# A change to a kernel

A Trainium2 kernel in raw Bass. Each change is traced through the code before it is run; then its result is given, and at the end why.

## The inputs

From the reference program:

~~~python
D_MODEL = 1024
BATCH = 1
SEQ = 256
DEPTH = 2
CTX_LEN = 256
GRID_W = 64
N_DIR = 2
N_BRANCH = 3
BRANCH_WIDTH = 512
RMS_EPS = 1e-6
NEG_INF = -1e30
RWKV_HEAD = 64
RWKV_HEADS = BRANCH_WIDTH // RWKV_HEAD
RWKV_DECAY_LORA = 64
RWKV_A_LORA = 64
RWKV_V_LORA = 32
RWKV_G_LORA = 128
RWKV_LNX_EPS = 64e-5
NA_HEAD = 64
NA_HEADS = BRANCH_WIDTH // NA_HEAD
NA_WIN_R = 8
NA_WIN_C = 16
NA_QC = 16
NA_BAND = NA_QC + NA_WIN_C
NA_NCB = GRID_W // NA_QC
MLSTM_HEADS = 4
MLSTM_DQK = 64
MLSTM_DV = BRANCH_WIDTH // MLSTM_HEADS
MLSTM_CHUNK = 64
GATE_CAP = 15.0
ROPE_ROT = MLSTM_DQK // 4
ROPE_BASE = 10000.0
N_EXPERTS = 64
TOP_K = 8
N_GROUPS = 8
TOPK_GROUPS = 4
D_EXPERT = 128
D_SHARED = 256
ROUTED_SCALE = 2.5
RWKV_COLS = 3 * BRANCH_WIDTH + N_DIR * RWKV_DECAY_LORA + N_DIR * RWKV_A_LORA + RWKV_G_LORA
NA_COLS = 3 * BRANCH_WIDTH
MLSTM_QK = MLSTM_HEADS * MLSTM_DQK
MLSTM_COLS = 2 * MLSTM_QK + 2 * BRANCH_WIDTH + 2 * N_DIR * MLSTM_HEADS
GATE_COLS = N_BRANCH * D_MODEL
~~~

The reference program's inputs, by name, type and shape:

~~~text
x: float32 [1, 256, 1024]
c: float32 [1, 1024]
ctx: float32 [1, 256, 1024]
c_ctx: float32 [1024]
w_ada: float32 [2, 1024, 6144]
b_ada: float32 [2, 6144]
norm1_g: float32 [2, 1024]
norm2_g: float32 [2, 1024]
w_in: float32 [2, 1024, 8080]
rw_mu: float32 [2, 1920]
rw_w0: float32 [2, 2, 512]
rw_w2: float32 [2, 2, 64, 512]
rw_a0: float32 [2, 2, 512]
rw_a2: float32 [2, 2, 64, 512]
rw_k_k: float32 [2, 512]
rw_k_a: float32 [2, 512]
rw_r_k: float32 [2, 8, 64]
rw_g2: float32 [2, 128, 512]
rw_lnx_g: float32 [2, 512]
rw_lnx_b: float32 [2, 512]
rw_v0: float32 [1, 512]
rw_v1: float32 [1, 512, 32]
rw_v2: float32 [1, 32, 512]
na_qn_g: float32 [2, 64]
na_kn_g: float32 [2, 64]
na_rpb: float32 [2, 8, 15, 31]
ml_i_bias: float32 [2, 2, 4]
ml_f_bias: float32 [2, 2, 4]
ml_norm_g: float32 [2, 512]
w_branch: float32 [2, 3, 512, 1024]
w_out: float32 [2, 1024, 1024]
moe_router: float32 [2, 1024, 64]
moe_bias: float32 [2, 64]
moe_w_gate: float32 [2, 64, 1024, 128]
moe_w_up: float32 [2, 64, 1024, 128]
moe_w_down: float32 [2, 64, 128, 1024]
sh_w_gate: float32 [2, 1024, 256]
sh_w_up: float32 [2, 1024, 256]
sh_w_down: float32 [2, 256, 1024]
~~~

## The kernel

This version passes the check below. Parts that the changes do not touch are left out, as marked.

~~~python
from contextlib import ExitStack
import numpy as np
import concourse.bass as bass
from concourse import mybir
F32 = mybir.dt.float32
U32 = mybir.dt.uint32
ALU = mybir.AluOpType
ACT = mybir.ActivationFunctionType
AX = mybir.AxisListType
P = 128
D = 1024
KD = D // P
SEQ = 256
CTX = 256
T = CTX + SEQ
DEPTH = 2
C = 512
KC = C // P
GRID_W = 64
HD = 64
HEADS = C // HD
L = 64
# ... lines 23 to 26 left out
E_ROUTED = 64
# ... lines 28 to 43 left out
DECAY = float(np.exp(-0.5))
LEVELS = (1, 2, 4, 8, 16, 32)
R_T, K_T, V_T, WD_T, AD_T, GD_T, GATE_T = 0, 4, 8, 12, 13, 14, 15
NQ_T, NK_T, MQ_T, MK_T, MO_T = 0, 4, 8, 10, 12
PAR = {}
def _par_layout():
    at = 0
# ... lines 51 to 59 left out
    at = 0
# ... lines 61 to 69 left out
def constants():
    c = np.zeros((P, NCST), np.float32)
    def put(name, a):
        at, n = CST[name]
# ... lines 74 to 76 left out
    half = np.arange(P) // HD
# ... lines 78 to 82 left out
    inv = (np.float32(10000.0) ** (-np.arange(16, dtype=np.float32) / np.float32(16))).astype(np.float32)
# ... lines 84 to 116 left out
class Signal:
    def __init__(self, sem, base=0):
        self.sem = sem
        self.base = base
    def at(self, n):
        return self.base + n
    def advance(self, n):
        self.base += n
# ... lines 125 to 142 left out
    def cst(self, name, rows=P):
        at, n = CST[name]
        return self.cst_sb[0:rows, at:at + n]
    def par(self, l, name, rows=P):
        at, n = PAR[name]
# ... lines 148 to 153 left out
    at, g = {2: (1, "n1"), 3: (1, "n1"), 8: (4, "n2"), 9: (4, "n2")}[b]
    for s in range(2):
        last = dve.scalar_tensor_tensor(
            out=k.mod[:, l, s, b * 4:(b + 1) * 4], in0=k.mod[:, l, s, b * 4:(b + 1) * 4], scalar=1.0,
            in1=k.par(l, g)[:, b * 4 - at * KD:(b + 1) * 4 - at * KD], op0=ALU.add, op1=ALU.mult)
# ... lines 159 to 176 left out
        last = pe.matmul(out, k.gate_ring[:, v % k.slots, c], h[:, c], start=c == 0, stop=c == KD - 1)
# ... lines 178 to 190 left out
def stage_start(nc, k, x, h, pr):
# ... lines 192 to 197 left out
    with ExitStack() as ctx:
# ... lines 199 to 205 left out
        ps = ctx.enter_context(nc.psum_tensor("mod_ps", [P, 2, 512], F32))
# ... lines 207 to 209 left out
        with nc.Block(no_gpsimd_drain=True) as block:
# ... lines 211 to 251 left out
                    pe.transpose(psT[:, j, 0:P], row[:, j % 2], k.cst("ident")).then_inc(turned.sem, 1)
# ... lines 253 to 263 left out
            def _(dve):
# ... lines 265 to 272 left out
                for b in range(ADA_FIRST):
                    dve.wait_ge(turned.sem, turned.at(b + 1))
# ... lines 275 to 292 left out
        def sb(name, shape):
            return ctx.enter_context(nc.sbuf_tensor(f"rt_{name}{l}", shape, F32))
# ... lines 295 to 301 left out
        self.bank = self.psT[:].rearrange("p s (q c) n -> p (s q) (c n)", q=2)
# ... lines 303 to 307 left out
def stage_norm(nc, k, l, x, h, t0, rt, xg, more_xg, sw):
# ... lines 309 to 314 left out
    M = len(segments) * E_ROUTED
    psScore, psBias = rt.bank[:, 1, 0:N], rt.bank[:, 0, 0:1]
    BY_DVE = 2
    with ExitStack() as ctx:
# ... lines 319 to 322 left out
        ps = ctx.enter_context(nc.psum_tensor(f"norm_ps{l}", [P, 512], F32))
# ... lines 324 to 329 left out
        with nc.Block(no_gpsimd_drain=True) as block:
            @block.sync
            def _(sp):
# ... lines 333 to 336 left out
                sp.dma_start(xg[:, 1:], xg[:, 0:1].broadcast_to([P, ROWS_AHEAD[l] - 3, D])).then_inc(k.cleared.sem, 16)
                sp.dma_start(more_xg, xg[:, 0:1].broadcast_to([P, 2, D])).then_inc(k.cleared.sem, 16)
            @block.scalar
            def _(act):
# ... lines 341 to 346 left out
                act.activation(rstd[:, t0:T], rstd[:, t0:T], ACT.Exp, scale=-0.5).then_inc(root_done.sem, 1)
# ... lines 348 to 416 left out
def stage_projection(nc, k, l, h, pr, pn, vna, vml):
    NBLK, NB = 10, 6
# ... lines 419 to 427 left out
    with ExitStack() as ctx:
        ps = ctx.enter_context(nc.psum_tensor(f"win_ps{l}", [P, NB, 512], F32))
        psA = ctx.enter_context(nc.psum_tensor(f"win_psA{l}", [P, 512], F32))
# ... lines 431 to 436 left out
        with nc.Block(no_gpsimd_drain=True) as block:
# ... lines 438 to 457 left out
            def _(pe):
# ... lines 459 to 469 left out
                def turn(a):
# ... lines 471 to 473 left out
                    pe.transpose(psT[:, 0:P], row[:, a % 2], k.cst("ident")).then_inc(ada_turned.sem, 1)
# ... lines 475 to 499 left out
            def _(act):
                def row_out(a):
# ... lines 502 to 504 left out
                    act.activation(row[:, a % 2], psA[:, 0:P], ACT.Copy).then_inc(ada_out.sem, 1)
                for n in range(4 * NBLK):
                    act.wait_ge(tile_done.sem, tile_done.at(n + 1))
                    if n < 36:
                        dst = (pr if n < 16 else pn if n < 32 else vna)[:, n % (16 if n < 32 else 4), first(n):T]
                        act.activation(dst, ps[:, n % NB, first(n):T], ACT.Copy).then_inc(tile_out.sem, 1)
                    else:
                        act.activation(vml[:, n % 4, :, 0:P], ps[:, n % NB].rearrange("p (h v) -> p h v", h=ML_HEADS),
                                       ACT.Copy).then_inc(tile_out.sem, 1)
# ... lines 514 to 518 left out
            def _(dve):
# ... lines 520 to 522 left out
                if NA:
# ... lines 524 to 526 left out
                    dve.memset(psA[:], 0.0).then_inc(zeroed.sem, 1)
# ... lines 528 to 581 left out
def stage_projection_by_seven(nc, k, l, h, pr, pn, vna, vml):
    NBLK, NB = 10, 8
# ... lines 584 to 599 left out
    first_of, pair_of, ends, bank = [], [], [], 0
# ... lines 601 to 610 left out
    with ExitStack() as ctx:
        def sb(name, shape):
            return ctx.enter_context(nc.sbuf_tensor(f"win_{name}{l}", shape, F32))
        ps = ctx.enter_context(nc.psum_tensor(f"win_ps{l}", [P, NB, 512], F32))
# ... lines 615 to 643 left out
        with nc.Block(no_gpsimd_drain=True) as block:
# ... lines 645 to 683 left out
            def _(act):
                for u, (pair, j, m) in enumerate(units):
                    q, n = first_of[u], 4 * j + m
                    act.wait_ge(done.sem, done.at(q + 1))
                    if pair:
                        if pair_of[u] >= 2:
                            act.wait_ge(taken.sem, taken.at(pair_of[u] - 1))
                        act.activation(p1[:, pair_of[u] % 2], ps[:, q % NB, 0:256], ACT.Copy).then_inc(act_out.sem, 1)
# ... lines 692 to 754 left out
def stage_attention(nc, k, l, pn, vna, h1):
# ... lines 756 to 758 left out
    NU = len(units)
# ... lines 760 to 770 left out
    with ExitStack() as ctx:
        def sb(name, shape):
            return ctx.enter_context(nc.sbuf_tensor(f"na_{name}{l}", shape, F32))
# ... lines 774 to 790 left out
        if NF:
            psG = ctx.enter_context(nc.psum_tensor(f"na_psG{l}", [P, T - c0], F32))
# ... lines 793 to 795 left out
        with nc.Block(no_gpsimd_drain=True) as block:
# ... lines 797 to 811 left out
            def _(act):
                for i in range(NP):
                    act.activation(ksq[:, i], pn[:, NK_T + i], ACT.Square).then_inc(sq_done.sem, 1)
# ... lines 815 to 821 left out
                for i in range(NP):
                    act.wait_ge(logged.sem, logged.at(i + 1))
                    act.activation(rk[:, i], rk[:, i], ACT.Exp, scale=-0.5).then_inc(rk_done.sem, 1)
                act.wait_ge(logged.sem, logged.at(NP + 1))
                act.activation(rq[:, qt0:4], rq[:, qt0:4], ACT.Exp, scale=-0.5).then_inc(rq_done.sem, 1)
# ... lines 827 to 832 left out
                def turned_out(v):
                    for e in range(2):
# ... lines 835 to 838 left out
                        act.activation(pt[:, e, 0:n], psT[:, e, 0:n], ACT.Copy).then_inc(pt_out.sem, 1)
# ... lines 840 to 859 left out
            def _(dve):
# ... lines 861 to 873 left out
                def scores_out(v):
# ... lines 875 to 878 left out
                    for e in range(2):
                        bank, scale = 2 * (v % 2) + e, rq[:, qt, 2 * hp + e:2 * hp + e + 1]
# ... lines 881 to 981 left out
def stage_mlstm(nc, k, l, pr, pn, vml, h1):
# ... lines 983 to 993 left out
    with ExitStack() as ctx:
        def sb(name, shape):
            return ctx.enter_context(nc.sbuf_tensor(f"ml_{name}{l}", shape, F32))
# ... lines 997 to 1020 left out
        psA = pp("psA", [P, 3, 512])
# ... lines 1022 to 1041 left out
        with nc.Block(no_gpsimd_drain=True) as block:
# ... lines 1043 to 1061 left out
            def _(act):
# ... lines 1063 to 1086 left out
                for u, (h, d) in enumerate(units):
# ... lines 1088 to 1100 left out
                    act.activation(bs[:, d, c0:T], psB[:, c0:T], ACT.Copy).then_inc(bs_done.sem, 1)
# ... lines 1102 to 1125 left out
            def _(dve):
# ... lines 1127 to 1153 left out
                def argue(u):
                    h, d = units[u]
                    dve.wait_ge(bs_done.sem, bs_done.at(u + 1))
                    dve.tensor_tensor(arg[:, d, c0:T].rearrange("p (j n) -> p j n", n=P),
                                      bs[:, d, c0:T].rearrange("p (j n) -> p j n", n=P),
                                      tri[:, d].unsqueeze(1).broadcast_to([P, NQ, P]), ALU.add).then_inc(arg_done.sem, 1)
# ... lines 1160 to 1212 left out
            def _(pe):
# ... lines 1214 to 1226 left out
                for i in range(6):
                    src = g[:, i * P:(i + 1) * P] if i < 4 else gc[:, (i - 4) * P:(i - 3) * P]
# ... lines 1229 to 1286 left out
def stage_rwkv_features(nc, k, l, pr, pn, sg, aa, kk, ka, g, h):
# ... lines 1288 to 1299 left out
    NT = len(order)
# ... lines 1301 to 1311 left out
    with ExitStack() as ctx:
        def sb(name, shape):
            return ctx.enter_context(nc.sbuf_tensor(f"rf_{name}{l}", shape, F32))
# ... lines 1315 to 1327 left out
        ps = ctx.enter_context(nc.psum_tensor(f"rf_ps{l}", [P, 4, 512], F32))
        psK = ctx.enter_context(nc.psum_tensor(f"rf_psK{l}", [P, 2, 512], F32))
        psG = ctx.enter_context(nc.psum_tensor(f"rf_psG{l}", [P, 2, 512], F32))
# ... lines 1331 to 1337 left out
        with nc.Block(no_gpsimd_drain=True) as block:
            @block.sync
            def _(sp):
# ... lines 1341 to 1346 left out
                else:
                    sp.wait_ge(shifted.sem, shifted.at(VS + KC))
                    sp.dma_start(k.d_vf, pr[:, V_T:V_T + KC]).then_inc(vf_moved.sem, 16)
# ... lines 1350 to 1359 left out
            def _(act):
# ... lines 1361 to 1403 left out
                for c in range(KC):
                    act.wait_ge(klogged.sem, klogged.at(c + 1))
                    act.activation(sq[:, c], sq[:, c], ACT.Exp, scale=-0.5).then_inc(kroot_done.sem, 1)
# ... lines 1407 to 1415 left out
            def _(dve):
# ... lines 1417 to 1445 left out
                def sums(n):
# ... lines 1447 to 1497 left out
            def _(pe):
# ... lines 1499 to 1512 left out
                for n, (kind, d, c) in enumerate(jobs):
# ... lines 1514 to 1523 left out
                    if kind in "wa":
                        src, wt = (pr[:, WD_T], w2) if kind == "w" else (pr[:, AD_T], a2)
# ... lines 1526 to 1530 left out
                    elif kind == "v1":
                        pe.wait_ge(shifted.sem, shifted.at(VS + KC))
                        for i in range(KC):
                            last = pe.matmul(ps[0:32, n % 4], v1[:, i], pr[:, V_T + i], start=i == 0, stop=i == KC - 1)
# ... lines 1535 to 1540 left out
        for x, n in zip((w_in, mix_done, sum_done, own_done, shifted, act_done, lora_done, lora_out, vf_moved, kk_raw,
                         ksq_done, ksum_done, kclamped, klogged, kroot_done, kk_done, ka_done, saved),
                        (16, 1, NT, NT, NT, 2, len(jobs), G, 16, KC, KC, KC, KC, KC, KC, KC, KC, 32)):
            x.advance(n)
        end_ahead(k, NF)
# ... lines 1546 to 1552 stand in the diff
    NCH = SEQ // L
    NST = T // L
    NV = T // P
    late = l == DEPTH - 1
    outs = range(NCH if late else 0, NST)
    with ExitStack() as ctx:
        def sb(name, shape):
            return [ctx.enter_context(nc.sbuf_tensor(f"sc_{name}{l}{d}", shape, F32)) for d in range(2)]
# ... lines 1561 to 1567 stand in the diff
        room = h[:].rearrange("p c t -> p (c t)").rearrange("p (b d o c n) -> p b d o c n", b=2, d=2, o=2, c=KC)
# ... lines 1569 to 1589 stand in the diff
        psS = [half(d, 2, 1) for d in range(2)]
        psY = [half(d, 3, 0) for d in range(2)]
        def chunk(d, n):
            seg, i = n // NCH, n % NCH
            return seg * NCH + (i if d == 0 else NCH - 1 - i)
        def columns(d, n):
            return slice(chunk(d, n) * L, (chunk(d, n) + 1) * L)
        def w(eng, d, name, n, count=1):
            s = sem[d][name]
            eng.wait_ge(s.sem, s.at(count + (n - (outs.start if name == "rows" else 0)) * per_step[name]))
        def y_read(n):
            return 1 + len(range(outs.start, max(n, outs.start)))
        eye = k.cst("eye").unsqueeze(1).broadcast_to([P, KC, L])
        with nc.Block(no_gpsimd_drain=True) as block:
            @block.scalar
            def _(act):
                def exponentials(d, n):
                    if n:
# ... lines 1608 to 1634 stand in the diff
                def step(n):
                    for m in range(1, 5):
                        for d in range(2):
                            copied(d, n, m)
# ... lines 1639 to 1643 left out
                                token_major(d, n)
                    if n + 2 < NST:
                        exponentials(0, n + 2)
                    for d in range(2):
# ... lines 1648 to 1654 stand in the diff
                        if n in outs:
                            w(act, d, "rows", n)
                            act.activation(y[:, d, :, chunk(d, n), 0:L], psY[d], ACT.Copy
                                           ).then_inc(sem[d]["yout"].sem, 1)
                        if n + 1 < NST:
# ... lines 1660 to 1662 left out
                for j in range(NV):
                    values(j)
                for d in range(2):
                    copied(d, 0, 0)
                for n in range(NST):
                    step(n)
                act.wait_ge(bonus_done.sem, bonus_done.at(1))
            def operands(eng, d, n):
                col = columns(d, n)
                w(eng, d, "exps", n)
                eng.tensor_tensor(bb[d][:], kk[:, :, col], aa[:, d, :, col], ALU.mult)
                eng.tensor_tensor(kd[d][:], ka[:, :, col], aa[:, d, :, col], ALU.mult)
                eng.drain()
                eng.tensor_tensor(kd[d][:], kd[d][:], pr[:, K_T:K_T + KC, col], ALU.add)
# ... lines 1677 to 1684 stand in the diff
                for b in range(2):
# ... lines 1686 to 1696 stand in the diff
                    f = j // NCH * NCH + max(j % NCH, NCH - 1 - j % NCH)
                    for d in range(2):
                        w(pool, d, "queries", f)
                    col = slice(j * L, (j + 1) * L)
# ... lines 1701 to 1709 left out
                    pool.tensor_tensor(both, both, k.par(l, "rk").unsqueeze(2).broadcast_to([P, KC, L]), ALU.mult)
                    pool.drain()
                    pool.tensor_tensor(kk[:, :, col], both, pr[:, R_T:R_T + KC, col], ALU.mult)
# ... lines 1713 to 1722 left out
            def _(dve):
                for d in range(2):
                    dve.memset(S[d][:], 0.0).then_inc(sem[d]["state"].sem, 1)
                    dve.memset(k.scratch[:, d:d + 1], 0.0).then_inc(sem[d]["yout"].sem, 1)
                dve.drain()
                def level_mask(d, m):
                    lev = k.cst(f"lev{d}").rearrange("p (m n) -> p m n", m=6)[:, m]
# ... lines 1730 to 1743 stand in the diff
                def inverse(d, n):
                    w(dve, d, "nn", n, 6)
                    dve.tensor_tensor(NT[d][:].rearrange("p (b c) n -> p b c n", b=2), psI[d],
                                      eye.rearrange("p (b c) n -> p b c n", b=2), ALU.add).then_inc(sem[d]["inv"].sem, 1)
                def masks(d, n):
                    if n < 2:
                        dve.wait_ge(filled.sem, filled.at(n + 1))
                    w(dve, d, "mats", n)
                    kept = k.cst(f"mra{d}").unsqueeze(1).broadcast_to([P, KC, P]).bitcast(U32)
                    for o in range(2):
                        last = dve.copy_predicated(M[n % 2][d][:, o], kept, psA[d][:, o])
                    last.then_inc(sem[d]["masked"].sem, 1)
                def add_products(d, n):
                    w(dve, d, "s", n)
                    dve.tensor_tensor(S2[d][:], S[d][:], psS[d], ALU.add)
# ... lines 1759 to 1765 stand in the diff
                        for d in range(2):
                            factor(d, n, m + 1)
                        if n + 1 < NST:
                            (rows_query if m % 2 else key_query)((m - 1) // 2, n + 1)
# ... lines 1770 to 1786 stand in the diff
                    operands(dve, d, 0)
                dve.wait_ge(filled.sem, filled.at(1))
                for d in range(2):
                    first_factor(d, 0)
                    masks(d, 0)
                for d in range(2):
                    factor(d, 0, 1)
                for n in range(NST):
                    step(n)
            @block.tensor
            def _(pe):
                heads = [(h, h // 2, (h % 2) * HD) for h in range(HEADS)]
                def values(j):
# ... lines 1800 to 1806 stand in the diff
                    w(pe, d, "feats", n)
                    if n:
# ... lines 1809 to 1820 stand in the diff
                    w(pe, d, "xi", n, m + 1)
                    if m:
                        w(pe, d, "wtout", n, m)
                    else:
                        w(pe, d, "masked", n)
# ... lines 1826 to 1835 stand in the diff
                            pe.matmul(psW[d][to:to + HD, hp], wt, x, start=True, stop=True)
                    def backward(hp, out):
                        for r in (0, HD):
                            to, wt, x = operands_of(hp, r)
                            last = pe.matmul(out[to:to + HD], x, wt, start=True, stop=True)
                        return last
                    if m < 5:
# ... lines 1843 to 1851 stand in the diff
                    else:
                        for hp in range(KC // 2):
                            for b in range(2):
                                last = backward(hp + b * KC // 2, psI[d][:, b, hp])
                    last.then_inc(sem[d]["nn"].sem, 1)
                def between(d, n, m):
# ... lines 1858 to 1860 left out
                    elif m == 1:
                        w(pe, d, "state", n)
                        pe.wait_ge(sem[d]["yout"].sem, sem[d]["yout"].at(y_read(n)))
                        for h, hp, r in heads:
                            pe.matmul(psR[d][r:r + HD, hp], ra[n % 2][d][r:r + HD, hp, 1], S[d][r:r + HD, hp],
                                      start=hp == 0, stop=False)
                    elif m == 2:
# ... lines 1868 to 1905 stand in the diff
                def rows_of_state(d, n):
                    if n in outs:
                        for h, hp, r in heads:
                            last = pe.matmul(psY[d][r:r + HD, hp], S[d][r:r + HD, hp], ra[n % 2][d][r:r + HD, hp, 0],
                                             start=False, stop=hp == KC - 1)
                        last.then_inc(sem[d]["rows"].sem, 1)
                def step(n):
# ... lines 1913 to 1921 stand in the diff
                        rows_of_chunk(d, n)
                    for d in range(2):
                        if n + 1 < NST:
                            level(d, n + 1, 0)
                        else:
                            rows_of_state(d, n)
                values(0)
                values(1)
                for d in range(2):
                    matrices(d, 0)
                values(2)
                values(3)
                for d in range(2):
                    level(d, 0, 0)
                for n in range(NST):
                    step(n)
        for d in range(2):
            for n in names:
                if n == "yout":
# ... lines 1941 to 1948 stand in the diff
        filled.advance(2)
def stage_rwkv_readout(nc, k, l, pr, bonus, g, y, h, late_gates):
    (y_sum, mean_ps, cen, sq_done, var_ps, logged, root_done, bon_ps, bon_out, scaled, affine, out_done, h_in) = k.signals(
        "ro_ysum", "ro_mean", "ro_centred", "ro_sq", "ro_var", "ro_log", "ro_root", "ro_bonus", "ro_bonus_out", "ro_scaled",
# ... lines 1953 to 1955 left out
    def rows(d, c):
        return y[:, d, c, t0 // L:T // L, 0:L]
    def blocks(t):
        return t.rearrange("p (n l) -> p n l", l=L)
    with ExitStack() as ctx:
        def sb(name, n):
            return ctx.enter_context(nc.sbuf_tensor(f"ro_{name}{l}", [P, n, N], F32))
# ... lines 1963 to 1966 left out
        psV = ctx.enter_context(nc.psum_tensor(f"ro_psV{l}", [P, KC, 512], F32))
        psB = ctx.enter_context(nc.psum_tensor(f"ro_psB{l}", [P, 2, 512], F32))
        with nc.Block(no_gpsimd_drain=True) as block:
# ... lines 1970 to 1975 left out
            def _(dve):
# ... lines 1977 to 1982 left out
                for c in range(KC):
                    dve.wait_ge(bon_ps.sem, bon_ps.at(c + 1))
                    dve.tensor_tensor(t1[:, c], psB[:, c % 2, 0:N], pr[:, V_T + c, t0:T], ALU.mult).then_inc(bon_out.sem, 1)
# ... lines 1986 to 1996 left out
            def _(act):
# ... lines 1998 to 2004 left out
                for c in range(KC):
                    act.wait_ge(logged.sem, logged.at(c + 1))
                    act.activation(root[:, c], root[:, c], ACT.Exp, scale=-0.5).then_inc(root_done.sem, 1)
# ... lines 2008 to 2014 left out
            def _(pe):
# ... lines 2016 to 2028 left out
                for c in range(KC):
                    pe.wait_ge(sq_done.sem, sq_done.at(c + 1))
                    pe.matmul(psV[:, c, 0:N], k.cst("blk"), sq[:, c], start=True, stop=True).then_inc(var_ps.sem, 1)
# ... lines 2032 to 2041 left out
def stage_merge(nc, k, l, pr, pn, x, h, late_gates, t0, x_source):
# ... lines 2043 to 2047 left out
    NG, NB = 3 * KD, 3 * KC
# ... lines 2049 to 2052 left out
    with ExitStack() as ctx:
# ... lines 2054 to 2058 left out
        psG = ctx.enter_context(nc.psum_tensor(f"mg_psG{l}", [P, 3, 512], F32))
        psY = ctx.enter_context(nc.psum_tensor(f"mg_psY{l}", [P, 3, 512], F32))
# ... lines 2061 to 2174 left out
def stage_moe(nc, k, l, x, t0, gj, ring, h, rt, xg, more_y):
# ... lines 2176 to 2178 left out
    NH, NP, NU, UNITS = expert_units(l)
# ... lines 2180 to 2190 left out
    (table, ht_late, rows_clear, waited, turned, xt_out, xg_done, xs_done, xa_done, flipped, flip_out, y_done, out0, out1, next_list,
     next_ps, next_out) = k.signals("xp_table", "ht_late", "xp_clear", "xp_waited", "xp_turned", "xp_xt", "xp_gu", "xp_sig", "xp_act", "xp_flip",
                          "xp_flip_out", "xp_y", "xp_out0", "xp_out1", "xp_next", "xp_next_ps", "xp_next_out", fresh=True)
    with ExitStack() as ctx:
        def sb(name, shape, dt=F32):
            return ctx.enter_context(nc.sbuf_tensor(f"rt_{name}{l}", shape, dt))
# ... lines 2197 to 2203 left out
        tok = sb("tok", [P, NU], U32)
# ... lines 2205 to 2242 left out
        psT, bank = rt.psT, rt.bank
        psG = ctx.enter_context(nc.psum_tensor(f"xp_psG{l}", [P, 2, 512], F32))
        psY = ctx.enter_context(nc.psum_tensor(f"xp_psY{l}", [P, 2, 512], F32))
# ... lines 2246 to 2253 left out
        psU = (psG, psY)
# ... lines 2255 to 2273 left out
        with nc.Block(no_gpsimd_drain=True) as block:
# ... lines 2275 to 2301 left out
            def _(pool):
                pool.memset(k.scratch[:, 0:1], 0.0).then_inc(y_done.sem, NU)
                pool.memset(k.scratch[:, 1:2], 0.0).then_inc(turned.sem, AHEAD)
# ... lines 2305 to 2317 left out
                def gather(r, u):
                    pool.wait_ge(turned.sem, rows_free(r, u))
# ... lines 2320 to 2348 left out
            def _(pe):
                for tt in range(NTT):
                    half = rt.halves[tt * P // CTX]
# ... lines 2352 to 2421 left out
                with pe.Fori(0, R) as r:
                    def turn(u):
# ... lines 2424 to 2428 left out
                        last.then_inc(turned.sem, 1)
# ... lines 2430 to 2443 left out
                    def flip(u):
# ... lines 2445 to 2447 left out
                        pe.transpose(psG[:, u % 2, 2 * P:3 * P], a[:, u % 2], k.cst("ident")).then_inc(flipped.sem, 1)
# ... lines 2449 to 2477 left out
            def _(act):
# ... lines 2479 to 2482 left out
                for tt in range(NTT):
                    for q in range(2):
# ... lines 2485 to 2487 left out
                        act.activation(ht[:, tt % 2, q * 4:q * 4 + 4], psH[:, q], ACT.Copy).then_inc(ht_out.sem, 1)
                for j in range(2):
                    act.wait_ge(gu_done.sem, gu_done.at(j + 1))
                    act.activation(sgs[:, j, 0:N], psU[j][:, 0, 0:N], ACT.Sigmoid).then_inc(sig_done.sem, 1)
                act.wait_ge(order_out.sem, order_out.at(1))
                R = loops(act)
                with act.Fori(0, R) as r:
                    def tokens_out(u):
                        act.wait_ge(turned.sem, n_at(r, u) + AHEAD + 1)
# ... lines 2497 to 2505 left out
                    def rows_out(u):
                        act.wait_ge(y_done.sem, n_at(r, u) + NU + 1)
                        act.wait_ge(stored[u % OUT].sem, out_free(r, u))
                        act.activation(y_rows[u % OUT][:, 0:512], psY[:, 0], ACT.Copy).then_inc(out0.sem, 1)
# ... lines 2510 to 2519 left out
            def _(dve):
# ... lines 2521 to 2585 left out
                dve.tensor_scalar(dg[:], k.cst("ident", NE)[:, 0:NE], key[0:NE], None, ALU.mult).then_inc(keyed.sem, 1)
# ... lines 2587 to 2626 left out
                dve.tensor_scalar(tok[:], dst[:], 3, None, ALU.logical_shift_right).then_inc(table.sem, 1)
# ... lines 2628 to 2663 left out
                with dve.Fori(0, R) as r:
# ... lines 2665 to 2704 left out
                    dve.tensor_scalar(tok[:], nxt[:], 3, None, ALU.logical_shift_right).then_inc(table.sem, 1)
# ... lines 2706 to 2710 left out
def stage_combine(nc, k, l, x, t0, gj, h=None, pr=None):
# ... lines 2712 to 2720 left out
    diag_done, summed, mixed, turned, x_done, out_done = k.signals(
# ... lines 2722 to 2727 left out
    with ExitStack() as ctx:
# ... lines 2729 to 2740 left out
        ps = ctx.enter_context(nc.psum_tensor(f"cb_ps{l}", [P, 2, KD, P], F32))
        d_y = k.d_y.rearrange("(t p g j) n -> t g p j n", p=P, g=NG, j=PER)
        with nc.Block(no_gpsimd_drain=True) as block:
# ... lines 2744 to 2763 left out
            if norm:
                @block.scalar
                def _(act):
# ... lines 2767 to 2775 left out
                    def modulate(tt, end):
                        act.wait_ge(scaled.sem, scaled.at(tt + 1))
                        s = tt * P // CTX
                        for c in range(end):
                            last = act.activation(h[:, c, tt * P:(tt + 1) * P], tmp[:, tt % 2, c], ACT.Identity,
                                                  scale=k.mod[:, l + 1, s, KD + c:KD + c + 1],
# ... lines 2782 to 2794 left out
            def _(dve):
# ... lines 2796 to 2811 left out
                def residual(tt):
                    dve.wait_ge(turned.sem, turned.at(tt + 1))
# ... lines 2814 to 2823 left out
                        dve.tensor_scalar(diag[:, tt * NP + i], k.cst("ident"), gj[:, n:n + 1], None, ALU.mult
                                          ).then_inc(diag_done.sem, 1)
                for tt in range(NTT):
                    for i, j in enumerate(BY_DVE):
# ... lines 2828 to 2831 left out
                        if i == 0:
                            if tt >= 2:
                                dve.wait_ge(turned.sem, turned.at(tt - 1))
# ... lines 2835 to 2854 left out
            def _(pe):
# ... lines 2856 to 2862 left out
                for tt in range(NTT):
# ... lines 2864 to 2877 left out
                    last.then_inc(turned.sem, 1)
# ... lines 2879 to 2890 left out
def hybrid_backbone_kernel(nc, d):
# ... lines 2892 to 2901 left out
    with ExitStack() as top:
# ... lines 2903 to 2913 left out
        pn = keep("pn", [P, 16, T])
        x = pn[:, NK_T:NK_T + KD]
        gj = [keep(f"gj{l}", [P, (T if l < DEPTH - 1 else CTX) // P * TOP_K]) for l in range(DEPTH)]
        for l in range(DEPTH):
            t0 = 0 if l < DEPTH - 1 else CTX
            with ExitStack() as lay:
                pr = lay.enter_context(nc.sbuf_tensor(f"pr{l}", [P, 16, T], F32))
# ... lines 2921 to 2969 left out
def layout(i):
# ... lines 2971 to 2974 left out
    def wt(w, cols=None):
# ... lines 2976 to 3047 left out
~~~

## The check

Each version is built for the chip and then run in the instruction-level simulator with its race detector on. The run must end, and the outputs must be finite and agree with the reference within bounds. A version can fail by a data race, a semaphore race, a deadlock, NaN or inf, wrong values, a read of memory that it has not written, or a refusal by the build. The simulator fills memory that was never written with NaN and refuses most reads of bytes that still belong to an earlier tile.

## Change 1, to the kernel above

~~~diff
--- before.py
+++ after.py
@@ -1546,7 +1546,7 @@
 def stage_rwkv_scan(nc, k, l, pr, pn, sg, aa, kk, ka, y, h):
     names = ("exps", "feats", "queries", "mats", "turned", "masked", "tok", "xi", "across", "nn", "wtout", "inv", "r",
              "rout", "u", "uout", "s", "rows", "yout", "state")
-    per_step = dict(exps=1, feats=1, queries=1, mats=1, turned=1, masked=1, tok=1, xi=6, across=5, nn=6, wtout=5, inv=1,
+    per_step = dict(exps=1, feats=1, queries=1, mats=1, turned=1, masked=1, tok=1, xi=6, across=4, nn=6, wtout=5, inv=1,
                     r=1, rout=1, u=1, uout=1, s=1, rows=1, yout=1, state=1)
     sem = [dict(zip(names, k.signals(*[f"scan{d}_{n}" for n in names]))) for d in range(2)]
     bonus_done, values_ps, values_out, filled = k.signals("scan_bonus", "scan_values_ps", "scan_values_out", "scan_filled")
@@ -1561,7 +1561,8 @@
         bb = sb("bb", [P, KC, L])
         kd = sb("kd", [P, KC, L])
         S2 = sb("S2", [P, KC, L])
-        ex = sb("ex", [P, 3, KC, L])
+        rise = sb("rise", [P, KC, L])
+        fall = [sb(f"fall{b}", [P, KC, L + 1]) for b in range(3)]
         ra = [sb("ra", [P, KC, 2, L]),
               [pn[:, NK_T + d].rearrange("p (c a n) -> p c a n", c=KC, a=2) for d in range(2)]]
         hat = [sb(f"hat{b}", [P, KC, 2, L]) for b in range(2)]
@@ -1569,21 +1570,20 @@
         M = [[room[:, b, d] for d in range(2)] for b in range(2)]
         NT = sb("NT", [P, KC, L])
         XI = sb("XI", [P, KC, L])
-        X0 = ctx.enter_context(nc.sbuf_tensor(f"sc_X0{l}", [P, 2, KC, L], F32))
+        X0 = [pn[0:HD, NK_T + 2 + d].rearrange("p (h n) -> p h n", h=HEADS) for d in range(2)]
         bk = sb("bk", [P, HEADS, L])
         uv = ctx.enter_context(nc.sbuf_tensor(f"sc_uv{l}", [P, NST, HEADS, L], F32))
         rhs = sb("rhsb", [P, KC, L])
         S = sb("S", [P, KC, L])
-        wl = [sb(f"wl{b}", [P, KC]) for b in range(3)]
         ps = [ctx.enter_context(nc.psum_tensor(f"sc_ps{l}{d}", [P, 4, 512], F32)) for d in range(2)]
         def half(d, bank, i):
             return ps[d][:, bank, i * 256:(i + 1) * 256].rearrange("p (c n) -> p c n", c=KC)
         psA = [ps[d][:, 0:2].rearrange("p b (h n) -> p b h n", n=P) for d in range(2)]
         psW = [half(d, 0, 0) for d in range(2)]
         psWT = [half(d, 1, 0) for d in range(2)]
-        psA2 = [half(d, 3, 1) for d in range(2)]
-        psV = [ps[d][:, 2].rearrange("p (c n) -> p c n", c=KC) for d in range(2)]
-        psBK = [[half(d, 2, o) for o in range(2)] for d in range(2)]
+        psA2 = [[half(d, 3 - o, 1)[0:HD] for o in range(2)] for d in range(2)]
+        psV = [ps[d][:, 2] for d in range(2)]
+        psBK = [ps[d][:, 2] for d in range(2)]
         psI = [ps[d][:, 0:2, 0:2 * L].rearrange("p b (c n) -> p b c n", c=KC // 2) for d in range(2)]
         psR = [half(d, 3, 0) for d in range(2)]
         psU = [half(d, 2, 0) for d in range(2)]
@@ -1608,27 +1608,21 @@
                         w(act, d, "feats", n - 1)
                         w(act, d, "queries", n - 1)
                     sums = sg[:, d, :, chunk(d, n)]
-                    incl, excl, total = sums[:, :, 1 - d:1 - d + L], sums[:, :, d:d + L], sums[:, :, L - d * L]
-                    act.activation(ex[d][:, 2], incl, ACT.Exp, scale=DECAY)
-                    act.activation(ex[d][:, 0], incl, ACT.Exp, scale=-DECAY)
-                    act.activation(ex[d][:, 1], excl, ACT.Exp, scale=-DECAY)
-                    act.activation(wl[n % 3][d][:], total, ACT.Exp, scale=-DECAY).then_inc(sem[d]["exps"].sem, 1)
+                    act.activation(rise[d][:], sums[:, :, 1 - d:1 - d + L], ACT.Exp, scale=DECAY)
+                    act.activation(fall[n % 3][d][:], sums, ACT.Exp, scale=-DECAY).then_inc(sem[d]["exps"].sem, 1)
                 def values(j):
                     act.wait_ge(values_ps.sem, values_ps.at(j + 1))
                     src = psV[j % 2]
                     for i, r in ((0, 0), (1, HD)):
                         at = uv[:, 2 * j + i]
-                        act.activation(at[HD:P, 0:HEADS:2], src[r:r + HD, :, 0:HD], ACT.Copy)
-                        last = act.activation(at[0:HD, 1:HEADS:2], src[r:r + HD, :, HD:P], ACT.Copy)
+                        last = act.activation(at[HD:P].rearrange("p h n -> p (h n)"), src[r:r + HD], ACT.Copy)
                     last.then_inc(values_out.sem, 1)
                 def copied(d, n, m):
                     w(act, d, "nn", n, m + 1)
                     act.activation(NT[d][:], psWT[d], ACT.Copy).then_inc(sem[d]["wtout"].sem, 1)
                 def token_major(d, n):
                     w(act, d, "turned", n)
-                    for o in range(2):
-                        last = act.activation(bk[d][:, o:HEADS:2], psBK[d][o], ACT.Copy)
-                    last.then_inc(sem[d]["tok"].sem, 1)
+                    act.activation(bk[d][:].rearrange("p h n -> p (h n)"), psBK[d], ACT.Copy).then_inc(sem[d]["tok"].sem, 1)
                 def right_side(d, n):
                     w(act, d, "r", n)
                     act.activation(rhs[d][:], psR[d], ACT.Copy, scale=0.5).then_inc(sem[d]["rout"].sem, 1)
@@ -1648,7 +1642,7 @@
                         at = uv[:, chunk(d, n)]
                         w(act, d, "u", n)
                         act.activation(at[0:HD, 0:HEADS:2], psU[d][0:HD], ACT.Copy)
-                        act.activation(at[HD:P, 1:HEADS:2], psU[d][HD:P], ACT.Copy).then_inc(sem[d]["uout"].sem, 1)
+                        act.activation(at[0:HD, 1:HEADS:2], psU[d][HD:P], ACT.Copy).then_inc(sem[d]["uout"].sem, 1)
                     if n + 2 < NST:
                         exponentials(1, n + 2)
                     for d in range(2):
@@ -1677,8 +1671,8 @@
                 eng.drain()
                 if n > 1:
                     w(eng, d, "turned", n - 2)
-                eng.tensor_tensor(hat[n % 2][d][:, :, 0], bb[d][:], ex[d][:, 2], ALU.mult)
-                eng.tensor_tensor(hat[n % 2][d][:, :, 1], kd[d][:], ex[d][:, 2], ALU.mult
+                eng.tensor_tensor(hat[n % 2][d][:, :, 0], bb[d][:], rise[d][:], ALU.mult)
+                eng.tensor_tensor(hat[n % 2][d][:, :, 1], kd[d][:], rise[d][:], ALU.mult
                                   ).then_inc(sem[d]["feats"].sem, 1)
             @block.gpsimd
             def _(pool):
@@ -1686,11 +1680,11 @@
                     pool.memset(room[:, b], 0.0)
                     if b == 0:
                         for d in range(2):
-                            pool.tensor_copy(X0[:, d], eye)
+                            pool.tensor_copy(X0[d], k.cst("eye", HD).unsqueeze(1).broadcast_to([HD, HEADS, L]))
                     pool.drain()
-                    for o, r in ((0, 0), (1, HD)):
+                    for o in range(2):
                         for d in range(2):
-                            pool.tensor_copy(room[r:r + HD, b, d, o, :, L:P], eye[r:r + HD])
+                            pool.tensor_copy(room[0:HD, b, d, o, :, L:P], eye[0:HD])
                     pool.drain()
                     pool.memset(k.scratch[:, 2 + b:3 + b], 0.0).then_inc(filled.sem, 1)
                 def bonus(j):
@@ -1730,14 +1724,17 @@
                     return lev.unsqueeze(1).broadcast_to([P, KC, L])
                 def rows_query(d, n):
                     w(dve, d, "exps", n)
-                    dve.tensor_tensor(ra[n % 2][d][:, :, 0], pr[:, R_T:R_T + KC, columns(d, n)], ex[d][:, 0], ALU.mult)
+                    dve.tensor_tensor(ra[n % 2][d][:, :, 0], pr[:, R_T:R_T + KC, columns(d, n)], fall[n % 3][d][:, :, 1 - d:1 - d + L],
+                                      ALU.mult)
                 def key_query(d, n):
                     dve.scalar_tensor_tensor(out=ra[n % 2][d][:, :, 1], in0=kk[:, :, columns(d, n)], scalar=-1.0,
-                                             in1=ex[d][:, 1], op0=ALU.mult, op1=ALU.mult
+                                             in1=fall[n % 3][d][:, :, d:d + L], op0=ALU.mult, op1=ALU.mult
                                              ).then_inc(sem[d]["queries"].sem, 1)
                 def first_factor(d, n):
                     w(dve, d, "mats", n)
-                    dve.copy_predicated(X0[:, d], level_mask(d, 0).bitcast(U32), psA2[d]).then_inc(sem[d]["xi"].sem, 1)
+                    for o in range(2):
+                        last = dve.copy_predicated(X0[d][:, o:HEADS:2], level_mask(d, 0)[0:HD].bitcast(U32), psA2[d][o])
+                    last.then_inc(sem[d]["xi"].sem, 1)
                 def factor(d, n, m):
                     w(dve, d, "nn", n, m)
                     dve.tensor_tensor(XI[d][:], psW[d], level_mask(d, m), ALU.mult).then_inc(sem[d]["xi"].sem, 1)
@@ -1759,7 +1756,7 @@
                 def decay(d, n):
                     if n in outs:
                         w(dve, d, "rows", n)
-                    dve.tensor_tensor(S[d][:], S2[d][:], wl[n % 3][d][:].unsqueeze(2).broadcast_to([P, KC, L]),
+                    dve.tensor_tensor(S[d][:], S2[d][:], fall[n % 3][d][:, :, L - d * L].unsqueeze(2).broadcast_to([P, KC, L]),
                                       ALU.mult).then_inc(sem[d]["state"].sem, 1)
                 def step(n):
                     for m in range(1, 5):
@@ -1770,17 +1767,18 @@
                     for d in range(2):
                         inverse(d, n)
                     if n + 1 < NST:
+                        first_factor(0, n + 1)
+                        masks(0, n + 1)
+                        first_factor(1, n + 1)
+                        masks(1, n + 1)
+                    if n + 1 < NST:
                         for d in range(2):
-                            first_factor(d, n + 1)
-                            masks(d, n + 1)
-                    for d in range(2):
-                        add_products(d, n)
-                    dve.drain()
-                    for d in range(2):
-                        decay(d, n)
-                        if n + 1 < NST:
+                            add_products(d, n)
+                        dve.drain()
+                        for d in range(2):
+                            decay(d, n)
                             factor(d, n + 1, 1)
-                    dve.drain()
+                        dve.drain()
                 for d in range(2):
                     rows_query(d, 0)
                     key_query(d, 0)
@@ -1800,7 +1798,7 @@
                     if j >= 2:
                         pe.wait_ge(values_out.sem, values_out.at(j - 1))
                     for hp in range(KC):
-                        last = pe.transpose(psV[j % 2][:, hp], pr[:, V_T + hp, j * P:(j + 1) * P], k.cst("ident"))
+                        last = pe.transpose(psV[j % 2][:, hp * P:(hp + 1) * P], pr[:, V_T + hp, j * P:(j + 1) * P], k.cst("ident"))
                     last.then_inc(values_ps.sem, 1)
                 def matrices(d, n):
                     w(pe, d, "queries", n)
@@ -1809,12 +1807,10 @@
                         w(pe, d, "inv", n - 1)
                         w(pe, d, "rout", n - 1)
                     for h, hp, r in heads:
-                        o = h % 2
-                        for a, q in enumerate((r, HD - r)):
-                            pe.matmul(psA[d][q:q + HD, o, hp], hat[n % 2][d][r:r + HD, hp, a],
-                                      ra[n % 2][d][r:r + HD, hp].rearrange("p a n -> p (a n)"), start=True, stop=True)
+                        pe.matmul(psA[d][:, h % 2, hp], hat[n % 2][d][r:r + HD, hp].rearrange("p a n -> p (a n)"),
+                                  ra[n % 2][d][r:r + HD, hp].rearrange("p a n -> p (a n)"), start=True, stop=True)
                     for h, hp, r in heads:
-                        last = pe.matmul(psA2[d][r:r + HD, hp], ra[n % 2][d][r:r + HD, hp, 1], hat[n % 2][d][r:r + HD, hp, 0],
+                        last = pe.matmul(psA2[d][h % 2][:, hp], ra[n % 2][d][r:r + HD, hp, 1], hat[n % 2][d][r:r + HD, hp, 0],
                                          start=True, stop=True)
                     last.then_inc(sem[d]["mats"].sem, 1)
                 def level(d, n, m):
@@ -1826,10 +1822,10 @@
                     def place(hp, r, m):
                         return HD - r if hp >= KC // 2 and m % 2 else r
                     def operands_of(hp, r):
+                        if m == 0:
+                            return place(hp, r, 1), M[n % 2][d][0:HD, r // HD, hp, L:P], X0[d][:, 2 * hp + r // HD]
                         at = place(hp, r, m)
-                        wt = M[n % 2][d][at:at + HD, r // HD, hp, L:P] if m == 0 else NT[d][at:at + HD, hp]
-                        x = X0[at:at + HD, d, hp] if m == 0 else XI[d][at:at + HD, hp]
-                        return place(hp, r, m + 1), wt, x
+                        return place(hp, r, m + 1), NT[d][at:at + HD, hp], XI[d][at:at + HD, hp]
                     def forward(hp):
                         for r in (0, HD):
                             to, wt, x = operands_of(hp, r)
@@ -1843,9 +1839,11 @@
                         for hp in range(KC // 2):
                             forward(hp)
                             last = backward(hp + KC // 2, psWT[d][:, hp + KC // 2])
-                        last.then_inc(sem[d]["across"].sem, 1)
+                        if m:
+                            last.then_inc(sem[d]["across"].sem, 1)
                         between(d, n, m)
-                        w(pe, d, "across", n, m + 1)
+                        if m:
+                            w(pe, d, "across", n, m)
                         for hp in range(KC // 2):
                             forward(hp + KC // 2)
                             last = backward(hp, psWT[d][:, hp])
@@ -1868,38 +1866,33 @@
                         if n == 0:
                             pe.wait_ge(values_out.sem, values_out.at(NV))
                         for h, hp, r in heads:
-                            q = HD - r
-                            last = pe.matmul(psR[d][r:r + HD, hp], M[n % 2][d][q:q + HD, h % 2, hp, L:P],
-                                             uv[q:q + HD, chunk(d, n), h], start=False, stop=hp == KC - 1)
+                            last = pe.matmul(psR[d][r:r + HD, hp], M[n % 2][d][HD:P, h % 2, hp, L:P],
+                                             uv[HD:P, chunk(d, n), h], start=False, stop=hp == KC - 1)
                         last.then_inc(sem[d]["r"].sem, 1)
                     elif m == 3:
-                        if d:
-                            w(pe, 0, "nn", n, m + 1)
                         for hp in range(KC):
-                            for o, e in ((0, d), (1, 1 - d)):
-                                r = o * HD
-                                for a, q in enumerate((r, HD - r)):
-                                    last = pe.matmul(psBK[e][o][q:q + HD, hp], hat[n % 2][e][r:r + HD, hp, a],
-                                                     k.cst("ident")[r:r + HD, r:r + HD], start=True, stop=True)
-                                if d and hp == KC - 1:
-                                    last.then_inc(sem[e]["turned"].sem, 1)
+                            last = pe.transpose(psBK[d][:, hp * P:(hp + 1) * P],
+                                                hat[n % 2][d][:, hp].rearrange("p a n -> p (a n)"), k.cst("ident"))
+                        last.then_inc(sem[d]["turned"].sem, 1)
                 def corrections(d, n):
                     w(pe, d, "rout", n)
                     w(pe, d, "inv", n)
                     w(pe, d, "tok", n)
+                    if n + 1 < NST:
+                        w(pe, d, "xi", n + 1)
                     for h, hp, r in heads:
                         last = pe.matmul(psU[d][r:r + HD, hp], NT[d][r:r + HD, hp], rhs[d][r:r + HD, hp],
                                          start=True, stop=True)
                     last.then_inc(sem[d]["u"].sem, 1)
                 def state_product(d, n):
                     w(pe, d, "uout", n)
+                    if n + 1 == NST:
+                        return
                     for h, hp, r in heads:
                         last = pe.matmul(psS[d][r:r + HD, hp], bk[d][:, h], uv[:, chunk(d, n), h], start=True, stop=True)
                     last.then_inc(sem[d]["s"].sem, 1)
                 def rows_of_chunk(d, n):
                     if n in outs:
-                        if n + 1 < NST:
-                            w(pe, d, "xi", n + 1)
                         for h, hp, r in heads:
                             pe.matmul(psY[d][r:r + HD, hp], uv[:, chunk(d, n), h], M[n % 2][d][:, h % 2, hp, 0:L],
                                       start=hp == 0, stop=False)
@@ -1913,9 +1906,10 @@
                     for m in range(1, 6):
                         for d in range(2):
                             level(d, n, m)
+                    if n + 1 < NST:
+                        for d in range(2):
+                            matrices(d, n + 1)
                     for d in range(2):
-                        if n + 1 < NST:
-                            matrices(d, n + 1)
                         corrections(d, n)
                     for d in range(2):
                         state_product(d, n)
@@ -1941,8 +1935,10 @@
                     sem[d][n].advance(y_read(NST))
                 elif n == "rows":
                     sem[d][n].advance(len(outs))
+                elif n == "s":
+                    sem[d][n].advance(NST - 1)
                 else:
-                    sem[d][n].advance(per_step[n] * NST + (n == "state"))
+                    sem[d][n].advance(per_step[n] * NST)
         bonus_done.advance(1)
         values_ps.advance(NV)
         values_out.advance(NV)
~~~

### Trace

1. The diff, hunk by hunk.
- `per_step`: `across` goes 5 to 4.
- Buffers: `ex`, `wl` and the old `X0` go. `rise`, three `fall` buffers of L+1 columns, and `X0` in `pn[0:HD, NK_T+2+d]` come.
- PSUM views: `psA2` becomes `[[half(d, 3 - o, 1)[0:HD] ...]]`, in banks 3 and 2. `psV` and `psBK` become flat views of bank 2.
- ACT: two exponentials per step; `values` copies into `uv[HD:P]`; `token_major` is one copy; the u result goes to `uv[0:HD]` for both head parities.
- `operands`: `rise` replaces `ex[..2]`.
- Pool: `X0` and identity fills on partitions 0:64.
- DVE: queries read `fall`; `first_factor` becomes two predicated copies; `decay` reads `fall`; in the step the last state update is dropped.
- PE: `values` slices; `matrices` with 128-row outputs; level 0 operands; `across` only when m > 0; `between` 2 and 3; an `xi` wait moved to `corrections`; `state_product` returns early; `matrices` for both d before `corrections`.
- Advances: `s` by NST-1, `state` by NST.

2. Space. Removed per partition: `ex` 2·3·4·64·4 = 6144 bytes, `wl` 2·3·16 = 96, `X0` 2·4·64·4 = 2048, together 8288. Added: `rise` 2·1024 = 2048 and `fall` 6·4·65·4 = 6240, together 8288. Growth is zero. The new `X0[d]` has 8·64 = 512 columns, exactly one `pn` tile of T = 512, and slots NK_T+2 and +3 are disjoint from `ra`'s NK_T and NK_T+1.

3. Counts. `across` now rises at levels 1 to 4, four times per step, and the wait count is m = 1..4, which agrees. `state` gets 1 from the memset plus NST-1 = 7 decays, so 8 = NST. `s` gets 7. The only `s` wait is in `add_products`, run for n+1 < NST. These counts all agree.

4. Does the three-slot `fall` get overwritten too early? `exponentials(d, n+2)` writes slot (n+2)%3, last used by step n-1, whose last reader is `decay(d, n-1)`. ACT waits for feats and queries of n+1. For n = 1, the query of step 2 is issued by DVE in step 1, after step 0's `decay` and its drain. The write into slot 0 is held until then. `rise` is single, and feats n-1 closes its reuse.

5. Layout of a head's matrices. `hat` flattened gives rows 0:64 for b and 64:128 for k. The u term is in `uv[0:HD]` and the values in `uv[HD:P]`. `between` 2 reads `M[HD:P]` with `uv[HD:P]`, and level 0 reads `M[0:HD]` with `X0` on 0:64. The partitions match. The fills put the identity at `room[0:HD, ..., L:P]`, on the same rows as `X0`.

6. Bank 2 in the steady loop. `matrices(d, n+1)` now writes `psA2[d][1]` at bank 2, columns 256:512, partitions 0:64. Could ACT still be reading `psBK[d]` in that bank? The wait on `inv` n implies nn count 6, and level 5 waits for wtout count 5, the copy of level 4. That covers `token_major(d, n)` if it is issued before that copy. The line choosing its m is among the omitted ones, so this place stays open and is not needed for the verdict.

7. The rest of the steady loop. `psU` uses bank 2 columns 0:256 and is written in `corrections`, which now waits for `xi` n+1, so both `first_factor` copies have finished. `psS` (bank 2, columns 256:512) comes later on PE. The next `matrices` is past level 1 of n+1, whose `xi` count 2 follows `add_products`. Bank 2 is protected there.

8. The start, where the order of calls did not change: `values(0)`, `values(1)`, `matrices(0, 0)`, `matrices(1, 0)`, `values(2)`, `values(3)`, then level 0. Is bank 2 free at each write? `values(0)` transposes into `psV[0]` = `ps[0][:, 2]`, all 512 columns, and increments `values_ps`. ACT reads it in two copies and then increments `values_out`. `matrices(0, 0)` waits for queries 0 and feats 0 only, since `if n:` skips inv and rout. Those depend on the exponentials, DVE and pool or DVE operands, not on `values_out`. Its last loop writes `psA2[0][1]`, bank 2 columns 256:512, partitions 0:64 of `ps[0]`. ACT's copy `src[r:r + HD]` with r = 0 reads these bytes too. No wait orders the two.

9. The next call makes it firmer. `values(2)` has j = 2 and waits for `values_out.at(1)`, an ACT event. It then transposes hp 0..3 over all of `ps[0][:, 2]`, replacing the `psA2[0][1]` that `matrices(0, 0)` has just produced. Its reader is DVE `first_factor(0, 0)`, which waits for mats 0 and, before that, `filled.at(1)`. Does PE wait for that read? The first `xi` wait on PE is in `level(0, 0, 0)`, after `values(3)`. So nothing holds `values(2)` back, and the write and the DVE read are unordered. `values(3)` does the same to `psA2[1][1]` in `ps[1]`.

10. Previously `psA2` was `half(d, 3, 1)`, bank 3, disjoint from `psV`; the move of o = 1 to bank 2 brought the overlap. Besides the same bytes, any PE write beside an ACT or DVE access of one bank and quadrant is the collision that the Trainium skill's PSUM page describes as a hardware error.

11. Operands elsewhere: pool touches only SBUF, the full 128×128 fp32 transposes fill one 512-byte column range each, and every matmul output stays in one bank. No refusal shows in the printed lines.

12. Ranking. The start-up conflict on bank 2 is independent of the omitted lines: `values(2)` against `first_factor(0, 0)` has no ordering path, and `matrices(0, 0)` against ACT's `values(0)` copy lacks one as well. Wrong values would follow if the race were ignored, but the race detector should report first. The forecast is a data race in PSUM bank 2 at the start of the scan.

Verdict before the run: it fails with a data race (chance of passing: 4 in 100).

### Result

The version failed with a data race.

~~~text
PsumBankConflict: PSUM bank conflict (core 0): PE WRITE(sc_ps00) and the earlier Activation READ(sc_ps00) both use PSUM bank 2, partitions 0-31, and nothing orders them: the earlier instruction is Activation instruction #330 and engine PE is only synchronized with Activation instructions through #327.
Prior Instruction I-3685 : ACT Activation wait:S[scan_values_ps_145]>=1 out=[dt.float32@sc_uv0_set+262144:[[4096, 64], [1, 512]]] in=[dt.float32@sc_ps00_set+1024:[[2048, 64], [1, 512]], 0, 1, 0] func=ActivationFunctionType.Copy 
Current Instruction I-4762 :  PE Matmult out=[dt.float32@sc_ps00_set+1280:[[2048, 64], [1, 64]]] in=[dt.float32@sc_hat000_set+32768:[[512, 64], [1, 64]], dt.float32@sc_ra00_set+32832:[[512, 64], [1, 64]]] start_tensor_calc=True stop_tensor_calc=True tile_size=(64, 64) tile_position=(64, 0) 
~~~

## Trying a fix

Step 8 found this: PE's write at sc_ps00_set+1280 is psA2[0][1] of matrices(0, 0), and I-3685, Activation #330, is a values(0) copy reading bank 2; PE has synchronized only through #327. Step 9's overwrite needs mending too, as does step 6's open psBK read. The repair finishes all values before matrices and adds a tok wait.

~~~diff
--- before.py
+++ after.py
@@ -1807,4 +1807,5 @@
                         w(pe, d, "inv", n - 1)
                         w(pe, d, "rout", n - 1)
+                        w(pe, d, "tok", n - 1)
                     for h, hp, r in heads:
                         pe.matmul(psA[d][:, h % 2, hp], hat[n % 2][d][r:r + HD, hp].rearrange("p a n -> p (a n)"),
@@ -1920,10 +1921,9 @@
                         else:
                             rows_of_state(d, n)
-                values(0)
-                values(1)
+                for j in range(NV):
+                    values(j)
+                pe.wait_ge(values_out.sem, values_out.at(NV))
                 for d in range(2):
                     matrices(d, 0)
-                values(2)
-                values(3)
                 for d in range(2):
                     level(d, 0, 0)
~~~

All four values calls and their ACT copies now end before PE writes psA2 in bank 2, and no transpose follows before first_factor reads it. NV is 4, so the count is reached without matrices. The tok wait asks for the count that corrections waits for later in the same step and changes no count; no cycle appears, since `token_major` waits for `turned`, which PE signals at level 3, before that `matrices`. The remaining risk is another fault behind this one, likely in left-out lines, such as a use of the pn tiles that hold X0. Chance of passing: 83 in 100.

The patched version passed the check.

The pass confirms that the start-up conflict is gone. The patched version was not run on a chip. The patch cures the fault: the first `matrices` now waits until ACT has made all its `values` copies. "as does step 6's open psBK read" guesses at the left-out placement of `token_major`; the `tok` hunk was not tested alone and may be surplus. The later `values_out` wait in `between` is now redundant.

## Why change 1 failed

The deciding rule is that two engines may not access one PSUM bank and quadrant without an order between them; the message and the Trainium skill's PSUM page both give it. Before the change `psA2` was `half(d, 3, 1)`, in bank 3, so the same call order was harmless.

A chip is at risk of harm: the page gives overlapping accesses as `PSUM_COLLISION` with mostly wrong reads, and a late copy would find V columns overwritten (not run).

The trace in hindsight. Step 8 decided it: it found the missing wait that the message reports.

Step 9's second conflict follows from the code but was not reported. The patched version does not have it, since all transposes of `values` precede `matrices`. Step 6 stayed open because the line that places `token_major` is left out, and neither run settles it. The patched version closes that place with a `tok` wait for n - 1 at the head of `matrices`.

To carry over. When a PSUM view moves into a bank that start-up code also uses, check the prologue apart from the steady loop: waits under `if n:` are absent on the first call, so some other wait must order each other engine's access to that bank, on the same 32-partition quadrant, with the new one.
